# A change to a kernel

A Trainium2 kernel in raw Bass. Each change is traced through the code before it is run; then its result is given, and at the end why.

## The inputs

From the reference program:

~~~python
D_MODEL = 2048
BATCH = 1
SEQ = 256
DEPTH = 1
HEAD_DIM = 128
MIX_WIDTH = D_MODEL
N_HEADS = MIX_WIDTH // HEAD_DIM
N_HEADS_MOBA = N_HEADS // 2
N_HEADS_DIL = N_HEADS - N_HEADS_MOBA
W_MOBA = N_HEADS_MOBA * HEAD_DIM
W_DIL = N_HEADS_DIL * HEAD_DIM
QKV_SPLITS = (W_MOBA, 2 * W_MOBA, 3 * W_MOBA, 3 * W_MOBA + W_DIL, 3 * W_MOBA + 2 * W_DIL)
ROT_DIM = HEAD_DIM // 4
ROPE_THETA = 500000.0
MOBA_BLOCK = 256
MOBA_TOPK = 3
MOBA_QCHUNK = 32
DIL_PAIRS = ((128, 1), (512, 4), (2048, 16))
DIL_BLOCK = 128
D_FF = 4 * D_MODEL
CONV_WIDTH = 3
RMS_EPS = 1e-6
SCALE = HEAD_DIM ** -0.5
NEG = -1e30
kernel_name = 'hymba_moba_dilated_convffn_block'
_drawn_inputs = setup_inputs
def setup_inputs(seed: int = 0) -> dict:
    key = jax.random.key(seed)
    ks = jax.random.split(key, 14)
    f32 = jnp.float32
    def nrm(k, shape, scale):
        return jax.random.normal(k, shape, f32) * scale
    def gain(k, n):
        return 1.0 + 0.02 * jax.random.normal(k, (DEPTH, n), f32)
    return {
        'x': jax.random.normal(ks[0], (BATCH, SEQ, D_MODEL), f32),
        'positions': jnp.broadcast_to(jnp.arange(SEQ, dtype=jnp.int32), (BATCH, SEQ)),
        'attn_pre_g': gain(ks[1], D_MODEL),
        'w_qkv': nrm(ks[2], (DEPTH, D_MODEL, 3 * MIX_WIDTH), D_MODEL ** -0.5),
        'moba_out_g': gain(ks[3], W_MOBA),
        'dil_out_g': gain(ks[4], W_DIL),
        'w_o': nrm(ks[5], (DEPTH, MIX_WIDTH, D_MODEL), MIX_WIDTH ** -0.5),
        'attn_post_g': gain(ks[6], D_MODEL),
        'ffn_pre_g': gain(ks[7], D_MODEL),
        'w_gate': nrm(ks[8], (DEPTH, D_MODEL, D_FF), D_MODEL ** -0.5),
        'w_up': nrm(ks[9], (DEPTH, D_MODEL, D_FF), D_MODEL ** -0.5),
        'conv_w': nrm(ks[10], (DEPTH, CONV_WIDTH, D_FF), CONV_WIDTH ** -0.5),
        'conv_b': nrm(ks[11], (DEPTH, D_FF), 0.01),
        'w_down': nrm(ks[12], (DEPTH, D_FF, D_MODEL), D_FF ** -0.5),
        'ffn_post_g': gain(ks[13], D_MODEL),
    }
def setup_inputs(seed=0):
    import zlib
    import numpy as np
    out = dict(_drawn_inputs(seed))
    spreads = {}
    factors = {'moba_out_g': 17.632,
     'dil_out_g': 16.813,
     'attn_post_g': 3.406,
     'ffn_pre_g': 3.417,
     'conv_b': 24.02,
     'ffn_post_g': 16.659}
    for name, (base, spread) in spreads.items():
        noise = np.random.default_rng([zlib.crc32(name.encode()), seed]).standard_normal(out[name].shape)
        drawn = base * np.exp(spread * noise) if base else spread * noise
        out[name] = __import__('jax').numpy.asarray(drawn.astype(out[name].dtype))
    for name, factor in factors.items():
        out[name] = (out[name] * factor).astype(out[name].dtype)
    return out
~~~

## The kernel

This version passes the check below. Parts that the changes do not touch are left out, as marked.

~~~python
from contextlib import ExitStack
import concourse.bass as bass
from concourse import mybir
ALU = mybir.AluOpType
ACT = mybir.ActivationFunctionType
AX_X = mybir.AxisListType.X
F32 = mybir.dt.float32
F32R = mybir.dt.float32r
I32 = mybir.dt.int32
P = 128
SEQ = 256
D = 2048
# ... lines 13 to 17 left out
TT = SEQ // P
KT = D // P
FT = DFF // P
CHUNK = 512
CT = CHUNK // P
QUADS = HEADS // CT
CHUNKS_PER_GROUP = GROUP_W // CHUNK
UNIT = 1024
RING = 4
CHUNK_UNITS = KT // 2
QUAD_UNITS = 3 * CHUNK_UNITS
OUT_CHUNKS = D // CHUNK
O_START = QUADS * QUAD_UNITS
O_UNITS = OUT_CHUNKS * CHUNK_UNITS
F_START = O_START + O_UNITS
# ... lines 33 to 48 left out
class Chain:
    def __init__(self, eng, sem):
        self.eng, self.sem, self.base, self.n = eng, sem, 0, 0
    def link(self, ins):
        ins.then_inc(self.sem, 1)
        self.n += 1
    def settle(self):
        self.eng.wait_ge(self.sem, self.base + self.n)
# ... lines 57 to 65 left out
def layer_kernel(nc, x, positions, attn_pre_g, w_qkv, moba_dil_g, w_o, attn_post_g, ffn_pre_g,
                 w_gate, w_up, conv, w_down, ffn_post_g, identity, score_mask, key_count,
                 rope_cols, out):
    with ExitStack() as ctx:
        def sb(name, shape, dt=F32):
            return ctx.enter_context(nc.sbuf_tensor(name, shape, dt))
        def sem(name):
            return ctx.enter_context(nc.semaphore(name))
# ... lines 74 to 77 left out
        resid = sb("resid", [P, TT, D])
        hT = sb("hT", [P, KT, 2, SEQ], F32R)
        hT_hi, hT_lo = hT[:, :, 0, :], hT[:, :, 1, :]
        stage = [sb(f"stage{s}", [P, UNIT]) for s in range(RING)]
        w_hi = [sb(f"w_hi{s}", [P, UNIT], F32R) for s in range(RING)]
        w_lo = [sb(f"w_lo{s}", [P, UNIT], F32R) for s in range(RING)]
        ident = sb("ident", [P, P])
        ones = sb("ones", [P, P])
# ... lines 86 to 88 left out
        cols = sb("cols", [P, 3 * KT])
# ... lines 90 to 99 left out
        rms_row = sb("rms_row", [P, TT])
# ... lines 101 to 107 left out
        KIB = 1024
# ... lines 109 to 142 left out
        y_gain = place("y_gain", [P, TT, D], at=48 * KIB)
# ... lines 144 to 156 left out
        X_PARTS = ((0, 256), (256, 512), (512, 1024), (1024, 1536), (1536, 2048))
        OPENING, WARM_UP = 3, 8
        table_warm = sb("table_warm", [P, 1])
        psum = ctx.enter_context(nc.psum_tensor("psum", [P, 8 * CHUNK], F32))
        bank = [psum[:, b * CHUNK:(b + 1) * CHUNK] for b in range(8)]
        Q_BANK, V_BANK, WARM_BANK, S_BANK, O_BANK = 0, 2, 5, 6, 7
# ... lines 163 to 171 left out
        GATE_BANKS, UP_BANKS = (0, 1, 4, 5), (2, 3, 6, 7)
        SSQ_COL = KEYS
        def opening_bank(b, kk):
            return bank[(2, 3, 6, 7, 4, 5)[2 * b + kk]]
        def rows_bank(b, kk):
            return bank[UP_BANKS[kk if b == 0 else (b + 1) % 4]]
        s_x = [sem(f"x_loaded{q}") for q in range(len(X_PARTS))]
        s_open_w = [sem(f"opening_weights_left_half{n}") for n in range(OPENING)]
# ... lines 180 to 184 left out
        s_const = sem("consts_loaded")
        s_rope_in = sem("rope_inputs_loaded")
        s_post_g = sem("post_gain_rows_loaded")
        s_ffn_g = sem("ffn_gain_rows_loaded")
        s_stage = [sem(f"stage_full{s}") for s in range(RING)]
        s_hi = sem("w_hi_ready")
# ... lines 191 to 196 stand in the diff
        s_sumsq = sem("sumsq_ready")
        s_var = sem("var_ready")
        s_rms = sem("rms_ready")
        s_diag = sem("diag_ready")
        s_bc = sem("broadcast_done")
# ... lines 202 to 228 left out
        s_y_out = sem("y_evacuated")
# ... lines 230 to 247 left out
        HALF = CHUNK_UNITS // 2
# ... lines 249 to 256 left out
        def head_done(i, place):
            if isinstance(i, int) and i == 0:
                return (CHUNK_UNITS, 3 * PAIR_UNITS, CHUNK_UNITS, 4 * PAIR_UNITS)[place // 2]
# ... lines 260 to 268 left out
        def v_done(i):
            return i * QUAD_UNITS + 3 * CHUNK_UNITS
        def y_done(c):
            return O_START + o_last[c] + 1
        def gate_done(i):
# ... lines 274 to 279 stand in the diff
        qkv_rows = w_qkv.rearrange("(k p) n -> p k n", p=P)
        o_rows = w_o.rearrange("(k p) n -> p k n", p=P)
        gate_rows = w_gate.rearrange("(k p) n -> p k n", p=P)
        up_rows = w_up.rearrange("(k p) n -> p k n", p=P)
        down_rows = w_down.rearrange("(k p) n -> p k n", p=P)
        block = ctx.enter_context(nc.Block())
        @block.sync
        def _(sp):
            def load(rnd, s, src, parts):
                wait_from(sp, s_lo, 4 * rnd + s - 3)
                dst = stage[s][:, :].rearrange("p (a n) -> p a n", a=parts)
                sp.dma_start(dst, src).then_inc(s_stage[s], 16)
            def load_x(q):
                cs = slice(*X_PARTS[q])
                sp.dma_start(resid[:, :, cs], x_rows[:, :, cs]).then_inc(s_x[q], 16)
# ... lines 295 to 297 left out
            def load_quad(i):
# ... lines 299 to 302 left out
                for n in range(QUAD_UNITS):
                    rnd, s = i * (QUAD_UNITS // RING) + n // RING, n % RING
# ... lines 305 to 317 left out
                    else:
                        kp = n % CHUNK_UNITS
                        load(rnd, s, qkv_rows[:, 2 * kp:2 * kp + 2, bass.ds(at(2), CHUNK)], 2)
            def load_constants():
                sp.dma_start(cols[:, KT:2 * KT], ffn_pre_g).then_inc(s_const, 16)
                sp.dma_start(cols[:, 2 * KT:3 * KT], moba_dil_g).then_inc(s_const, 16)
# ... lines 324 to 337 left out
            def load_ffn(i):
                for n in range(F_UNITS):
                    rows = gate_rows if n < CHUNK_UNITS else up_rows
                    kp = n % CHUNK_UNITS
# ... lines 342 to 352 left out
            for t in range(TT):
                for c in (0, 2):
                    sp.wait_ge(s_res, t * OUT_CHUNKS + c + 1)
                    sp.dma_start(out_rows[:, t, c * CHUNK:(c + 1) * CHUNK],
                                 y_out[:, t, c * CHUNK:(c + 1) * CHUNK]).then_inc(s_store, 16)
            sp.wait_ge(s_store, 16 * OUT_CHUNKS * TT)
        @block.scalar
        def _(act):
            act.dma_start(cols[:, 0:KT], attn_pre_g).then_inc(s_cols, 16)
# ... lines 362 to 365 left out
            def high_part(rnd, s):
                act.wait_ge(s_stage[s], 16 * (rnd + 1))
                wait_from(act, s_used, 4 * rnd + s - 3)
                nc.scalar.copy(w_hi[s][:, :], stage[s][:, :]).then_inc(s_hi, 1)
            def opening_high_left(n):
                act.wait_ge(s_open_w[n], 16)
                nc.scalar.copy(w_hi[n][:, 0:CHUNK], stage[n][:, 0:CHUNK]).then_inc(s_open_hi, 1)
            def opening_high_right(n):
                act.wait_ge(s_stage[n], 16)
                nc.scalar.copy(w_hi[n][:, CHUNK:UNIT], stage[n][:, CHUNK:UNIT]).then_inc(s_hi, 1)
            def opening_row_high(k):
                act.wait_ge(s_open_xT, k + 1)
                kk = k % 2
                nc.scalar.activation(hT_hi[:, k, :], opening_bank(k // 2, kk)[:, kk * SEQ:(kk + 1) * SEQ],
                                     ACT.Copy, scale=cols[:, k:k + 1]).then_inc(s_hT_hi, 1)
            def residual_high(b, done, gain):
                act.wait_ge(s_xT, done + b + 1)
                for kk in range(2):
# ... lines 384 to 390 stand in the diff
            def attend(i, n, at):
                for h in range(CT):
                    g = i * CT + (h - CT)
                    if n == at[h] + 4:
                        act.wait_ge(s_max, g + 1)
                        for t, (a, b) in enumerate(((0, P), (P, KEYS))):
                            nc.scalar.activation(exps[:, a:b], masked[:, a:b], ACT.Exp, scale=SCALE,
                                                 bias=neg_max[:, t:t + 1]).then_inc(s_exp, 1)
                    if n == at[h] + 7:
                        act.wait_ge(s_pT, g + 1)
                        nc.scalar.copy(pT[:, :], bank[O_BANK][:, 0:KEYS]).then_inc(s_pT_out, 1)
                    if n == at[h] + 8:
                        act.wait_ge(s_pv, g + 1)
                        nc.scalar.copy(oT[:, bass.ds(g, 1), :],
                                       bank[O_BANK][:, 0:SEQ]).then_inc(s_o_out, 1)
                        act.wait_ge(s_sq_sum, g + 2)
                        nc.scalar.activation(o_sq[:, :], bank[O_BANK][:, 0:SEQ],
                                             ACT.Square).then_inc(s_o_out, 1)
            def head_cross(i, place):
                act.wait_ge(s_used, head_done(i, place))
# ... lines 411 to 413 left out
                nc.scalar.copy(gate_cross[place % 2][:, :],
                               bank[head_bank(i, place)][:, SEQ:2 * SEQ]).then_inc(s_qk_cross, 1)
            def v_rows(i):
                act.wait_ge(s_used, v_done(i))
                for t in range(TT):
                    nc.scalar.activation(V[:, t, :], bank[V_BANK + t][:, :], ACT.Copy,
                                         scale=rms_row[:, t:t + 1]).then_inc(s_v_out, 1)
            def mix_high(half):
                act.wait_ge(s_mix, (half + 1) * CT)
# ... lines 423 to 428 stand in the diff
                        if n == 0:
                            opening_row_high(0)
                            opening_high_left(0)
                            opening_row_high(1)
                            opening_high_right(0)
                        if 1 <= n < OPENING:
# ... lines 435 to 438 left out
                        if OPENING <= n < KT // 2:
                            residual_high(n, -OPENING, 0)
                        if OPENING - 1 <= n < KT // 2:
                            high_part((n + 1) // RING, (n + 1) % RING)
                        if n == KT // 2 - 1:
                            high_part((n + 2) // RING, (n + 2) % RING)
                        if n > KT // 2 + 1:
# ... lines 446 to 471 left out
            def y_squares(c, t, b, signal):
                wait_from(act, signal, c * TT + t)
                nc.scalar.activation(chunk_trash[:, :], bank[b][:, :], ACT.Square,
                                     accum_out=y_sumsq[:, t, c:c + 1]).then_inc(signal, 1)
            for m in range(O_UNITS):
# ... lines 477 to 482 left out
                for c in range(OUT_CHUNKS - 1):
                    if m == min(o_last[c] + 4, O_UNITS - 1):
                        act.wait_ge(s_used, y_done(c))
                        for t in range(TT):
                            y_squares(c, t, 2 * c + t, s_y_sq)
            def high_parts_ahead(n0, n1):
                for n in range(n0, n1):
                    high_part((F_START + n) // RING, n % RING)
# ... lines 491 to 502 stand in the diff
                    return
                act.wait_ge(s_used, gate_done(i))
                if not (isinstance(i, int) and i == 0 and j < 2):
                    act.wait_ge(s_gate_out, i * CT + (j - 1))
                nc.scalar.copy(gate_cross[j % 2][:, :],
                               bank[GATE_BANKS[j]][:, SEQ:2 * SEQ]).then_inc(s_gate_cross, 1)
            def up_cross_out(i, n):
# ... lines 510 to 512 left out
                act.wait_ge(s_used, up_done(i))
                if not (isinstance(i, int) and i == 0 and j < 2):
                    act.wait_ge(s_up_sum, i * CT + (j - 1))
                nc.scalar.copy(up_cross[j % 2][:, :],
                               bank[UP_BANKS[j]][:, SEQ:2 * SEQ]).then_inc(s_up_cross, 1)
            def ffn_gelu(i, n):
                j = n - 12
                if not 0 <= j < CT:
                    return
                wait_from(act, s_up_out, i * CT)
                act.wait_ge(s_conv, i * CT + j + 1)
# ... lines 524 to 540 stand in the diff
            def ffn(i):
                for n in range(F_UNITS):
                    high_part(i * (F_UNITS // RING) + F_START // RING + n // RING, n % RING)
                    up_cross_out(i - 1, n)
                    gate_cross_out(i, n)
                    ffn_gelu(i, n)
# ... lines 547 to 549 left out
            def down(i):
                for n in range(D_UNITS):
                    if n % 4 == 0:
                        kk = n // 4
                        wait_from(act, s_used, i * D_UNITS + (D_START + n - 4)
# ... lines 555 to 575 left out
            for t in range(TT):
                for c in (1, 3):
                    act.wait_ge(s_res, t * OUT_CHUNKS + c + 1)
# ... lines 579 to 581 left out
        def _(pool):
            chain = Chain(pool, s_pool)
            nc.gpsimd.memset(ones[:, :], 1.0).then_inc(s_ones, 1)
# ... lines 585 to 589 left out
            def inverse_root(k, dst=rms_row):
                pool.wait_ge(s_var, k + 1)
                nc.gpsimd.tensor_tensor(dst[:, :], var[:, :], minus_half[:, :], ALU.pow).then_inc(s_rms, 1)
            inverse_root(0)
            pool.wait_ge(s_table, 1)
            def rotate(idx, t, h):
# ... lines 596 to 600 left out
                nc.gpsimd.tensor_tensor(t[0:ROT, h, :], t[0:ROT, h, :], sh[:, :], ALU.add).then_inc(s_rope, 1)
            def add_squares(i, h, group):
# ... lines 603 to 605 left out
                nc.gpsimd.tensor_tensor(sq_sum[group][:, :], sq_sum[group][:, :], o_sq[:, :],
                                        ALU.add).then_inc(s_sq_sum, 1)
# ... lines 608 to 619 left out
            for h in range(CT):
                add_squares(QUADS, h, 1)
            inverse_root(2, group_row)
            def inverse_root_of(t, k):
                pool.wait_ge(s_var, k + 1)
                nc.gpsimd.tensor_tensor(rms_row[:, t:t + 1], var[:, t:t + 1], minus_half[:, t:t + 1],
# ... lines 626 to 631 stand in the diff
                nc.gpsimd.tensor_tensor(act_g[:, j, :], act_g[:, j, :], rms_bc[:, :],
                                        ALU.mult).then_inc(s_gelu_rms, 1)
            pool.wait_ge(s_bc_copied, 4)
            with pool.Fori(0, F_ITERS) as i:
                for j in range(CT):
                    scale_gelu(i, j)
# ... lines 638 to 640 left out
        def _(dve):
            chain = Chain(dve, s_dve)
            def low_part(rnd, s):
                dve.wait_ge(s_hi, 4 * rnd + s + 1)
                wait_from(dve, s_used, 4 * rnd + s - 3)
                nc.vector.tensor_tensor(w_lo[s][:, :], stage[s][:, :], w_hi[s][:, :].bitcast(F32),
                                        ALU.subtract).then_inc(s_lo, 1)
            def opening_low_left(n):
                dve.wait_ge(s_open_hi, n + 1)
                nc.vector.tensor_tensor(w_lo[n][:, 0:CHUNK], stage[n][:, 0:CHUNK],
                                        w_hi[n][:, 0:CHUNK].bitcast(F32), ALU.subtract).then_inc(s_open_lo, 1)
            def opening_low_right(n):
                dve.wait_ge(s_hi, n + 1)
                nc.vector.tensor_tensor(w_lo[n][:, CHUNK:UNIT], stage[n][:, CHUNK:UNIT],
                                        w_hi[n][:, CHUNK:UNIT].bitcast(F32), ALU.subtract).then_inc(s_lo, 1)
            def opening_row_low(k):
                kk = k % 2
                dve.wait_ge(s_hT_hi, k + 1)
                nc.vector.scalar_tensor_tensor(
                    out=hT_lo[:, k, :], in0=opening_bank(k // 2, kk)[:, kk * SEQ:(kk + 1) * SEQ],
                    scalar=cols[:, k:k + 1], in1=hT_hi[:, k, :].bitcast(F32),
                    op0=ALU.mult, op1=ALU.subtract).then_inc(s_hT_lo, 1)
            def residual_low(b, done, gain):
                for kk in range(2):
                    k = 2 * b + kk
                    dve.wait_ge(s_hT_hi, done + (k if b == 0 else 2 * b + 1) + 1)
                    nc.vector.scalar_tensor_tensor(
# ... lines 668 to 673 stand in the diff
            def mean_square_of(t):
                nc.vector.tensor_scalar(var[:, t:t + 1], sumsq[:, t:t + 1], 1.0 / D, EPS,
                                        ALU.mult, ALU.add).then_inc(s_var, 1)
            def mean_square(width):
                nc.vector.tensor_scalar(var[:, :], sumsq[:, :], 1.0 / width, EPS,
                                        ALU.mult, ALU.add).then_inc(s_var, 1)
            def diagonals(k, factor=rms_row):
                dve.wait_ge(s_rms, k + 1)
                for t in range(TT):
                    nc.vector.tensor_scalar(diag[:, t, :], ident[:, :], factor[:, t:t + 1], None,
                                            ALU.mult).then_inc(s_diag, 1)
            def keep_broadcast(k, dst, b):
                dve.wait_ge(s_bc, k + 1)
                nc.vector.tensor_copy(dst[:, :], bank[b][:, 0:SEQ]).then_inc(s_bc_copied, 1)
# ... lines 688 to 705 left out
            def sine_inputs():
# ... lines 707 to 711 left out
                nc.vector.tensor_scalar(cos_arg[:, :], cos_arg[:, :], -1.0, 1.5707963267948966,
                                        ALU.mult, ALU.add).then_inc(s_angle, 1)
            def sign_sines():
                dve.wait_ge(s_sin, 2)
                nc.vector.tensor_scalar(rope_sin[:, :], rope_sin[:, :], rope_c[:, 1:2], None,
                                        ALU.mult).then_inc(s_table, 1)
            def attend(i, n, at, group):
                for h in range(CT):
                    g = i * CT + (h - CT)
                    if n == at[h] + 4:
# ... lines 722 to 729 left out
                        nc.vector.tensor_scalar(neg_max[:, :], row_max[:, :], -SCALE, None,
                                                ALU.mult).then_inc(s_max, 1)
                    if n == at[h] + 5:
# ... lines 733 to 743 left out
                        for t, (a, b) in enumerate(((0, P), (P, KEYS))):
                            nc.vector.tensor_scalar(probs[:, a:b], probs[:, a:b], rden[:, t:t + 1], None,
                                                    ALU.mult).then_inc(s_prob, 1)
            def take_head(i, place):
# ... lines 748 to 750 left out
                dve.wait_ge(s_used, head_done(i, place))
                wait_from(dve, s_score, i * CT + (h - CT + 1) if not first else 0)
                if first and part == 0:
                    nc.vector.tensor_tensor(t[:, h, :], bank[Q_BANK + h // 2][:, (h % 2) * SEQ:(h % 2 + 1) * SEQ],
                                            rms_bc[:, :], ALU.mult).then_inc(left, 1)
# ... lines 756 to 783 left out
            def quad(i):
                first = isinstance(i, int) and i == 0
                last = isinstance(i, int) and i == QUADS - 1
                for n in range(QUAD_UNITS):
# ... lines 788 to 816 left out
                    if first and n == 9:
                        dve.wait_ge(s_sumsq, TT * OUT_CHUNKS)
# ... lines 819 to 844 left out
            def take_y(c, t, k):
                dve.wait_ge(s_y_sq, k + 1)
                nc.vector.tensor_tensor(y_gain[:, t, c * CHUNK:(c + 1) * CHUNK], bank[2 * c + t][:, :],
                                        post_g[:, c * CHUNK:(c + 1) * CHUNK], ALU.mult).then_inc(s_y_out, 1)
            dve.wait_ge(s_post_g, 16)
            for m in range(O_UNITS):
# ... lines 851 to 863 left out
                for c in range(OUT_CHUNKS - 1):
                    if m == min(o_last[c] + 4, O_UNITS - 1):
                        for t in range(TT):
                            take_y(c, t, c * TT + t)
            def add_y(c, t, a=0, b=CHUNK):
                cs = slice(c * CHUNK + a, c * CHUNK + b)
                nc.vector.scalar_tensor_tensor(out=resid[:, t, cs], in0=y_gain[:, t, cs],
                                               scalar=rms_row[:, t:t + 1], in1=resid[:, t, cs],
                                               op0=ALU.mult, op1=ALU.add).then_inc(s_resid, 1)
            c = OUT_CHUNKS - 1
            dve.wait_ge(s_y_sq, c * TT + 1)
            add_up(y_sumsq, 0, 1)
            mean_square_of(0)
            take_y(c, 0, c * TT)
            dve.wait_ge(s_rms, 4)
# ... lines 879 to 887 stand in the diff
            take_y(c, 1, c * TT + 1)
            dve.wait_ge(s_rms, 5)
            dve.wait_ge(s_y_out, OUT_CHUNKS * TT)
            add_y(0, 1, 0, CHUNK // 2)
            add_y(0, 1, CHUNK // 2, CHUNK)
            def take_gate(i, n):
# ... lines 894 to 900 left out
                dve.wait_ge(s_used, gate_done(i))
# ... lines 902 to 906 left out
                nc.vector.tensor_tensor(gate[:, :], bank[GATE_BANKS[j]][:, 0:SEQ], gate_cross[j % 2][:, :],
                                        ALU.add).then_inc(s_gate_out, 1)
# ... lines 909 to 916 left out
                nc.vector.scalar_tensor_tensor(out=acc[:, 2:SEQ], in0=gate[:, 0:SEQ - 2], scalar=col(0),
                                               in1=acc[:, 2:SEQ], op0=ALU.mult, op1=ALU.add).then_inc(s_conv, 1)
            def take_up(i, n):
# ... lines 920 to 922 left out
                dve.wait_ge(s_used, up_done(i))
# ... lines 924 to 927 left out
                nc.vector.tensor_tensor(up_sum[:, :], bank[UP_BANKS[j]][:, 0:SEQ], up_cross[j % 2][:, :],
                                        ALU.add).then_inc(s_up_sum, 1)
                dve.wait_ge(s_up_sum, f + 1)
                dve.wait_ge(s_gelu_rms, f + 1)
                nc.vector.tensor_tensor(aT[:, bass.ds(f, 1), :], up_sum[:, :],
                                        act_g[:, j, :], ALU.mult).then_inc(s_up_out, 1)
            for n in range(F_UNITS):
                if n < KT // 2:
                    if n == 7:
# ... lines 937 to 955 stand in the diff
                    keep_broadcast(3, rms_bc, S_BANK)
                    dve.wait_ge(s_bc_copied, 4)
                if n > KT // 2 + 1:
                    low_part((F_START + n) // RING, n % RING)
                take_gate(0, n)
            def ffn(i):
                for n in range(F_UNITS):
                    low_part(i * (F_UNITS // RING) + F_START // RING + n // RING, n % RING)
# ... lines 964 to 970 left out
            def down(i):
                for n in range(D_UNITS):
                    if n % 4 == 0:
                        kk = n // 4
                        dve.wait_ge(s_a_hi, i * 2 + kk + 1)
                        nc.vector.tensor_tensor(a_lo[kk][:, :, :], aT[:, bass.ds(i * 4 + 2 * kk, 2), :],
                                                a_hi[kk][:, :, :].bitcast(F32), ALU.subtract).then_inc(s_a_lo, 1)
# ... lines 978 to 984 left out
            def take_down(b):
                t, cs = b // OUT_CHUNKS, slice(b % OUT_CHUNKS * CHUNK, (b % OUT_CHUNKS + 1) * CHUNK)
                nc.vector.tensor_tensor(y_out[:, t, cs], bank[b][:, :], ffn_g[:, cs],
                                        ALU.mult).then_inc(s_d_out, 1)
            def finish_rows(t):
                last = (t + 1) * OUT_CHUNKS - 1
                for b in range(t * OUT_CHUNKS, last):
# ... lines 992 to 997 left out
                dve.wait_ge(s_rms, 7 + t)
                dve.wait_ge(s_d_out, last + 1)
                for c in range(OUT_CHUNKS):
                    cs = slice(c * CHUNK, (c + 1) * CHUNK)
                    nc.vector.scalar_tensor_tensor(out=y_out[:, t, cs], in0=y_out[:, t, cs],
                                                   scalar=rms_row[:, t:t + 1], in1=resid[:, t, cs],
                                                   op0=ALU.mult, op1=ALU.add).then_inc(s_res, 1)
            dve.wait_ge(s_ffn_g, 16)
            for t in range(TT):
# ... lines 1007 to 1015 stand in the diff
                    ins = nc.tensor.transpose(rows_bank(b, kk)[:, kk * SEQ + t * P:kk * SEQ + (t + 1) * P],
                                              resid[:, t, k * P:(k + 1) * P], ident[:, :])
                return ins
            def transpose_residual(b, b_done):
                if b >= 3:
                    pe.wait_ge(s_hT_lo, b_done + 2 * max(b - 4, 0) + 2)
# ... lines 1022 to 1027 stand in the diff
                    ins = nc.tensor.matmul(bank[b][:, t * P:(t + 1) * P], ones[:, :], diag[:, t, :],
                                           start=True, stop=True)
                ins.then_inc(s_bc, 1)
            def opening_transposes(k):
                kk = k % 2
                for t in range(TT):
                    ins = nc.tensor.transpose(
                        opening_bank(k // 2, kk)[:, kk * SEQ + t * P:kk * SEQ + (t + 1) * P],
                        resid[:, t, k * P:(k + 1) * P], ident[:, :])
                ins.then_inc(s_open_xT, 1)
            def opening_products(n, kk, a, b, start=False):
                for j in range(CT):
                    o = bank[Q_BANK + j // 2][:, (j % 2) * SEQ:(j % 2 + 1) * SEQ]
                    w = slice(kk * CHUNK + j * P, kk * CHUNK + (j + 1) * P)
                    ins = nc.tensor.matmul(o, a[n][:, w], b[:, 2 * n + kk, :], start=start and j % 2 == 0,
                                           stop=False, skip_group_check=True)
                return ins
            def opening_half(n, kk):
                pe.wait_ge(s_hT_hi, 2 * n + kk + 1)
                pe.wait_ge((s_open_hi, s_hi)[kk], n + 1)
                opening_products(n, kk, w_hi, hT_hi, n == 0 and kk == 0)
                pe.wait_ge((s_open_lo, s_lo)[kk], n + 1)
                opening_products(n, kk, w_lo, hT_hi)
                pe.wait_ge(s_hT_lo, 2 * n + kk + 1)
                return opening_products(n, kk, w_hi, hT_lo)
            def column_unit(rnd, s, kp, first_bank):
                pe.wait_ge(s_lo, 4 * rnd + s + 1)
                for kk in range(2):
                    k = 2 * kp + kk
                    for j in range(CT):
# ... lines 1058 to 1061 left out
                        nc.tensor.matmul(o, w_hi[s][:, w], hT_hi[:, k, :], start=False,
                                         stop=False, skip_group_check=True)
                        ins = nc.tensor.matmul(o, w_lo[s][:, w], hT_hi[:, k, :], start=False,
                                               stop=(k == KT - 1), skip_group_check=True)
                ins.then_inc(s_used, 1)
            def pair_unit(rnd, s, kq, banks):
                pe.wait_ge(s_lo, 4 * rnd + s + 1)
                for kk in range(4):
                    k = 4 * kq + kk
                    for j in range(2):
                        w = slice(kk * PAIR + j * P, kk * PAIR + (j + 1) * P)
                        nc.tensor.matmul(bank[banks[j]][:, :], w_hi[s][:, w], hT[:, k, :, :],
                                         start=(k == 0), stop=False, skip_group_check=True)
                    for j in range(2):
                        w = slice(kk * PAIR + j * P, kk * PAIR + (j + 1) * P)
                        ins = nc.tensor.matmul(bank[banks[j]][:, SEQ:2 * SEQ], w_lo[s][:, w],
# ... lines 1078 to 1089 stand in the diff
                            nc.tensor.matmul(bank[banks[j]][:, :], w_hi[s][:, w], hT[:, k, :, :],
                                             start=(k == 0), stop=False, skip_group_check=True)
                        for j in range(j0, j0 + 2):
                            w = slice(kk * CHUNK + j * P, kk * CHUNK + (j + 1) * P)
# ... lines 1094 to 1099 stand in the diff
                for kk in range(2):
                    k = 2 * kp + kk
                    w = slice(kk * CHUNK, (kk + 1) * CHUNK)
                    for t in tiles:
                        ts = slice(t * P, (t + 1) * P)
                        o = bank[banks + t][:, :]
                        nc.tensor.matmul(o, lo[:, k, ts], w_hi[s][:, w], start=(k == 0), stop=False,
                                         skip_group_check=True)
                        nc.tensor.matmul(o, hi[:, k, ts], w_lo[s][:, w], start=False, stop=False,
                                         skip_group_check=True)
                        ins = nc.tensor.matmul(o, hi[:, k, ts], w_hi[s][:, w], start=False, stop=last and kk == 1,
                                               skip_group_check=True)
                if TT - 1 in tiles:
                    ins.then_inc(s_used, 1)
                return ins
            def group_squares(g):
                pe.wait_ge(s_sq_sum, (g + 1) * GROUP_HEADS + 2)
                for t in range(TT):
                    ins = nc.tensor.matmul(bank[O_BANK][:, SSQ_COL + t:SSQ_COL + t + 1],
                                           sq_sum[g][:, t * P:(t + 1) * P], ones[:, 0:1],
                                           start=True, stop=True)
                ins.then_inc(s_ssq, 1)
            def attend(i, n, at):
# ... lines 1123 to 1135 left out
                for h in range(CT):
# ... lines 1137 to 1145 left out
                    if n == at[h] + 3:
                        pe.wait_ge(s_prob, 2 * g + 2)
                        for j in range(3):
                            ins = nc.tensor.transpose(bank[O_BANK][:, j * P:(j + 1) * P],
                                                      probs[:, j * P:(j + 1) * P], ident[:, :])
                        ins.then_inc(s_pT, 1)
# ... lines 1152 to 1154 left out
            def quad(i):
                first = isinstance(i, int) and i == 0
                last = isinstance(i, int) and i == QUADS - 1
                for n in range(QUAD_UNITS):
                    rnd, s, kp = i * (QUAD_UNITS // RING) + n // RING, n % RING, n % CHUNK_UNITS
                    if first and n < OPENING:
# ... lines 1161 to 1167 left out
                        opening_half(n, 1).then_inc(s_used, 1)
                    if first and OPENING <= n < KT // 2:
                        pe.wait_ge(s_hT_lo, 2 * n + 2)
# ... lines 1171 to 1180 left out
                    if n == 2 * CHUNK_UNITS:
                        if first:
                            pe.wait_ge(s_hT_lo, KT)
# ... lines 1184 to 1220 left out
            for m, (c, kp) in enumerate(o_units[:-HALF]):
# ... lines 1222 to 1227 left out
                if m == GROUP_B_AT + HALF // 2:
# ... lines 1229 to 1231 left out
                row_unit((O_START + m) // RING, m % RING, kp, 2 * c, mixT_hi, mixT_lo, m == o_last[c])
                attend(QUADS, m, ATTEND_TAIL)
                if m == GROUP_AT:
                    group_squares(1)
                if m == GROUP_AT + 1:
                    broadcast(2, S_BANK)
            for t in range(TT):
                for m in range(O_UNITS - HALF, O_UNITS):
# ... lines 1240 to 1276 stand in the diff
            ffn(0)
            with pe.Fori(1, F_ITERS) as i:
                ffn(i)
            def down_rows_of(n, t, first, cols=range(2)):
                kk, half, s, k = n // 4, n % 4 // 2, n % RING, n % 2
                ts = slice(t * P, (t + 1) * P)
                for a, w in ((a_lo, w_hi), (a_hi, w_lo), (a_hi, w_hi)):
                    for c in cols:
                        ins = nc.tensor.matmul(
                            bank[t * OUT_CHUNKS + 2 * half + c], a[kk][:, k, ts],
                            w[s][:, c * CHUNK:(c + 1) * CHUNK],
                            start=(first and n in (0, 2) and a is a_lo), stop=False, skip_group_check=True)
                return ins
            def down(i):
                first = isinstance(i, int) and i == 0
                for n in range(D_UNITS):
# ... lines 1293 to 1299 left out
                    pe.wait_ge(s_lo, i * D_UNITS + (D_START + n + 1))
                    for t in range(TT):
                        ins = down_rows_of(n, t, first)
                    ins.then_inc(s_used, 1)
# ... lines 1304 to 1307 left out
            for n in range(RING):
                pe.wait_ge(s_a_lo, i * 2 + 1)
                pe.wait_ge(s_lo, i * D_UNITS + (D_START + n + 1))
                for t in range(TT):
                    ins = down_rows_of(n, t, False)
                ins.then_inc(s_used, 1)
            for t in range(TT):
                for half in range(2):
                    for c in range(2):
                        for n in (RING + 2 * half, RING + 2 * half + 1):
                            if t == 0:
                                pe.wait_ge(s_a_lo, i * 2 + 2)
                                pe.wait_ge(s_lo, i * D_UNITS + (D_START + n + 1))
                            ins = down_rows_of(n, t, False, (c,))
                        ins.then_inc(s_down, 1)
# ... lines 1323 to 1337 left out
    return np.eye(P, dtype=np.float32), mask, count.astype(np.float32), rope
# ... lines 1339 to 1371 left out
~~~

## The check

Each version is built for the chip and then run in the instruction-level simulator with its race detector on. The run must end, and the outputs must be finite and agree with the reference within bounds. A version can fail by a data race, a semaphore race, a deadlock, NaN or inf, wrong values, a read of memory that it has not written, or a refusal by the build. The simulator fills memory that was never written with NaN and refuses most reads of bytes that still belong to an earlier tile. The race detector takes semaphore waits and drains, with what follows from them, as order. Queue order serves between TensorE's matmuls and transposes, except in the row-tile case below; on another engine it does not order a compute instruction's write after an earlier compute instruction's read, whatever the distance. It also counts as data races, when nothing orders them, two engines on one PSUM bank and 32-partition quadrant, reads included; two matmuls from different row tiles of one tiling mode into one bank and quadrant; and two Pool instructions in which different Q7 cores both read or both write the same 16 partitions, the cores being counted from each operand's start partition. A wait on an engine's compute instruction covers its earlier compute instructions. Most reads of SBUF or PSUM bytes last written under another tensor's name are refused, padding included.

## Change 1, to the kernel above

~~~diff
--- before.py
+++ after.py
@@ -191,6 +191,10 @@
         s_lo = sem("w_lo_ready")
         s_used = sem("unit_used")
         s_xT = sem("resid_transposed")
+        s_resid_far = sem("far_chunks_updated")
+        s_front_xT = sem("front_k_tiles_transposed")
+        s_front_hi = sem("front_hT_hi_ready")
+        s_front_lo = sem("front_hT_lo_ready")
         s_hT_hi = sem("hT_hi_ready")
         s_hT_lo = sem("hT_lo_ready")
         s_resid = sem("resid_updated")
@@ -274,6 +278,9 @@
             return i * F_UNITS + (F_START + CHUNK_UNITS)
         def up_done(i):
             return i * F_UNITS + (F_START + F_UNITS)
+        FRONT = 4
+        def resid_done(c, t):
+            return 1 + 2 * t if c == 0 else 2 + 2 * c + t
         DOWN_DONE = D_START + D_ITERS * D_UNITS
         x_rows = x.rearrange("(t p) d -> p t d", p=P)
         out_rows = out.rearrange("(t p) d -> p t d", p=P)
@@ -384,7 +391,17 @@
                     k = 2 * b + kk
                     nc.scalar.activation(hT_hi[:, k, :], rows_bank(b, kk)[:, kk * SEQ:(kk + 1) * SEQ],
                                          ACT.Copy, scale=cols[:, gain + k:gain + k + 1]).then_inc(s_hT_hi, 1)
+            def front_row_high(t, k):
+                b, kk = k // 2, k % 2
+                act.wait_ge(s_front_xT, 2 * t + b + 1)
+                cs = slice(kk * SEQ + t * P, kk * SEQ + (t + 1) * P)
+                nc.scalar.activation(hT_hi[:, k, t * P:(t + 1) * P], rows_bank(b, kk)[:, cs],
+                                     ACT.Copy, scale=cols[:, KT + k:KT + k + 1]).then_inc(s_front_hi, 1)
             def residual_sumsq(t, c):
+                if resid_waits[0] and c < 2:
+                    act.wait_ge(s_resid, resid_done(c, t))
+                elif resid_waits[0]:
+                    act.wait_ge(s_resid_far, (c - 2) * TT + t + 1)
                 cs = slice(c * CHUNK, (c + 1) * CHUNK)
                 nc.scalar.activation(trash[:, t, cs], resid[:, t, cs], ACT.Square,
                                      accum_out=x_sumsq[:, t, c:c + 1]).then_inc(s_sumsq, 1)
@@ -423,6 +440,7 @@
                 nc.scalar.copy(mixT_hi[:, half * CT:(half + 1) * CT, :],
                                oT[:, half * CT:(half + 1) * CT, :]).then_inc(s_mix_hi, 1)
             act.wait_ge(s_cols, 16)
+            resid_waits = [False]
             def quad(i):
                 for n in range(QUAD_UNITS):
                     if isinstance(i, int) and i == 0:
@@ -491,12 +509,15 @@
             c = OUT_CHUNKS - 1
             act.wait_ge(s_y_first, 1)
             y_squares(c, 0, 2 * c, s_y_sq)
-            high_parts_ahead(0, RING - 1)
+            high_parts_ahead(0, 2)
+            for k in range(FRONT):
+                front_row_high(0, k)
             act.wait_ge(s_used, y_done(c))
             y_squares(c, 1, 2 * c + 1, s_y_sq)
-            for k in range(2):
-                act.wait_ge(s_resid, k + 1)
-                residual_sumsq(0, k)
+            high_parts_ahead(2, RING - 1)
+            for k in range(FRONT):
+                front_row_high(1, k)
+            resid_waits[0] = True
             def gate_cross_out(i, n):
                 j = n - 11
                 if not 0 <= j < CT:
@@ -524,17 +545,16 @@
                 nc.scalar.activation(act_g[:, j, :], conv_acc[j % 2][:, :],
                                      ACT.Gelu_apprx_tanh).then_inc(s_gelu, 1)
             for n in range(F_UNITS):
-                if n < KT // 2:
-                    residual_high(n, KT // 2 - OPENING, KT)
+                if FRONT // 2 <= n < KT // 2:
+                    residual_high(n, KT // 2 - OPENING - FRONT // 2, KT)
                 if n == 1:
                     high_parts_ahead(RING - 1, RING)
                 if 2 <= n < KT // 2:
                     high_parts_ahead(n + 2, n + 3)
                 if n > KT // 2 + 1:
                     high_parts_ahead(n, n + 1)
-                if 1 <= n <= 6:
-                    t, k = ((0, 2), (0, 3), (1, 0), (1, 1), (1, 2), (1, 3))[n - 1]
-                    act.wait_ge(s_resid, (k + 1, OUT_CHUNKS + k + 2)[t])
+                for t, k in ((), ((0, 0), (1, 0)), ((0, 1), (1, 1)), (), ((0, 2), (1, 2)), (),
+                             ((0, 3), (1, 3)))[n] if n < 7 else ():
                     residual_sumsq(t, k)
                 gate_cross_out(0, n)
                 ffn_gelu(0, n)
@@ -626,6 +646,14 @@
                                         ALU.pow).then_inc(s_rms, 1)
             inverse_root_of(0, 3)
             inverse_root_of(1, 4)
+            pool.wait_ge(s_rms, 5)
+            for c in (2, 3):
+                for t in range(TT):
+                    pool.wait_ge(s_y_out, c * TT + t + 1)
+                    cs = slice(c * CHUNK, (c + 1) * CHUNK)
+                    nc.gpsimd.scalar_tensor_tensor(out=resid[:, t, cs], in0=y_gain[:, t, cs],
+                                                   scalar=rms_row[:, t:t + 1], in1=resid[:, t, cs],
+                                                   op0=ALU.mult, op1=ALU.add).then_inc(s_resid_far, 1)
             inverse_root(5)
             def scale_gelu(i, j):
                 pool.wait_ge(s_gelu, i * CT + j + 1)
@@ -668,6 +696,14 @@
                         out=hT_lo[:, k, :], in0=rows_bank(b, kk)[:, kk * SEQ:(kk + 1) * SEQ],
                         scalar=cols[:, gain + k:gain + k + 1], in1=hT_hi[:, k, :].bitcast(F32),
                         op0=ALU.mult, op1=ALU.subtract).then_inc(s_hT_lo, 1)
+            def front_row_low(t, k):
+                b, kk = k // 2, k % 2
+                dve.wait_ge(s_front_hi, t * FRONT + (k if b == 0 else FRONT - 1) + 1)
+                cs, ts = slice(kk * SEQ + t * P, kk * SEQ + (t + 1) * P), slice(t * P, (t + 1) * P)
+                nc.vector.scalar_tensor_tensor(
+                    out=hT_lo[:, k, ts], in0=rows_bank(b, kk)[:, cs],
+                    scalar=cols[:, KT + k:KT + k + 1], in1=hT_hi[:, k, ts].bitcast(F32),
+                    op0=ALU.mult, op1=ALU.subtract).then_inc(s_front_lo, 1)
             def add_up(parts, t0=0, t1=TT):
                 chain.link(nc.vector.tensor_reduce(sumsq[:, t0:t1], parts[:, t0:t1, :], AX_X, ALU.add))
                 chain.settle()
@@ -879,9 +915,9 @@
             dve.wait_ge(s_y_out, c * TT + 1)
             add_y(0, 0)
             low_part(F_START // RING, 0)
-            add_y(1, 0)
-            add_y(2, 0)
-            add_y(3, 0)
+            low_part(F_START // RING, 1)
+            for k in range(FRONT):
+                front_row_low(0, k)
             dve.wait_ge(s_y_sq, OUT_CHUNKS * TT)
             add_up(y_sumsq, 1, 2)
             mean_square_of(1)
@@ -937,19 +973,20 @@
                         dve.wait_ge(s_sumsq, 2 * TT * OUT_CHUNKS)
                         add_up(x_sumsq)
                         mean_square(D)
-                    residual_low(n, KT, KT)
+                    if n >= FRONT // 2:
+                        residual_low(n, KT - FRONT, KT)
                     if n == 7:
                         diagonals(5)
                         low_part((F_START + n + 2) // RING, (n + 2) % RING)
                     if n == 0:
-                        low_part(F_START // RING, 1)
+                        for k in range(FRONT):
+                            front_row_low(1, k)
+                        add_y(1, 0)
                         add_y(1, 1)
                     if n == 1:
                         low_part(F_START // RING, 2)
+                    if n == 2:
                         low_part(F_START // RING, RING - 1)
-                        add_y(2, 1)
-                    if n == 2:
-                        add_y(3, 1)
                     if 2 <= n < 7:
                         low_part((F_START + n + 2) // RING, (n + 2) % RING)
                 if n == 9:
@@ -1007,9 +1044,9 @@
                 finish_rows(t)
         @block.tensor
         def _(pe):
-            def stay_warm(products):
+            def stay_warm(products, b=WARM_BANK):
                 for _ in range(products):
-                    nc.tensor.matmul(bank[WARM_BANK][:, 0:P], ones[:, :], ones[:, :], start=True, stop=True)
+                    nc.tensor.matmul(bank[b][:, 3 * P:4 * P], ones[:, :], ones[:, :], start=True, stop=True)
             def transpose_rows(b, t):
                 for kk in range(2):
                     k = 2 * b + kk
@@ -1022,6 +1059,8 @@
                 for t in range(TT):
                     ins = transpose_rows(b, t)
                 ins.then_inc(s_xT, 1)
+            def front_transposes(t, b):
+                transpose_rows(b, t).then_inc(s_front_xT, 1)
             def broadcast(k, b):
                 pe.wait_ge(s_diag, (k + 1) * TT)
                 for t in range(TT):
@@ -1078,12 +1117,10 @@
                                                hT_hi[:, k, :], start=False, stop=(k == KT - 1),
                                                skip_group_check=True)
                 ins.then_inc(s_used, 1)
-            def split_unit(rnd, s, kp, banks, opening=False):
+            def split_unit(rnd, s, kp, banks):
                 pe.wait_ge(s_lo, 4 * rnd + s + 1)
                 for kk in range(2):
                     k = 2 * kp + kk
-                    if opening:
-                        pe.wait_ge(s_hT_lo, KT + k + 1)
                     for j0 in range(0, CT, 2):
                         for j in range(j0, j0 + 2):
                             w = slice(kk * CHUNK + j * P, kk * CHUNK + (j + 1) * P)
@@ -1094,6 +1131,26 @@
                             ins = nc.tensor.matmul(bank[banks[j]][:, SEQ:2 * SEQ], w_lo[s][:, w],
                                                    hT_hi[:, k, :], start=False, stop=(k == KT - 1),
                                                    skip_group_check=True)
+                ins.then_inc(s_used, 1)
+            def front_wide(n, t):
+                pe.wait_ge(s_hi, F_START + n + 1)
+                ts = slice(t * P, (t + 1) * P)
+                for kk in range(2):
+                    k = 2 * n + kk
+                    pe.wait_ge(s_front_lo, t * FRONT + k + 1)
+                    for j in range(CT):
+                        o = bank[GATE_BANKS[j]].rearrange("p (a n) -> p a n", a=2)[:, :, ts]
+                        nc.tensor.matmul(o, w_hi[n][:, kk * CHUNK + j * P:kk * CHUNK + (j + 1) * P],
+                                         hT[:, k, :, ts], start=(k == 0 and t == 0), stop=False,
+                                         skip_group_check=True)
+            def front_narrow(n):
+                pe.wait_ge(s_lo, F_START + n + 1)
+                for kk in range(2):
+                    for j in range(CT):
+                        ins = nc.tensor.matmul(bank[GATE_BANKS[j]][:, SEQ:2 * SEQ],
+                                               w_lo[n][:, kk * CHUNK + j * P:kk * CHUNK + (j + 1) * P],
+                                               hT_hi[:, 2 * n + kk, :], start=False, stop=False,
+                                               skip_group_check=True)
                 ins.then_inc(s_used, 1)
             def row_unit(rnd, s, kp, banks, hi, lo, last, tiles=range(TT)):
                 pe.wait_ge(s_lo, 4 * rnd + s + 1)
@@ -1240,37 +1297,49 @@
                     c, kp = o_units[m]
                     ins = row_unit((O_START + m) // RING, m % RING, kp, 2 * c, mixT_hi, mixT_lo,
                                    m == o_last[c], (t,))
+                    if t == 1 and m == O_UNITS - HALF + 1:
+                        pe.wait_ge(s_y_out, OUT_CHUNKS * TT - 1)
+                        pe.wait_ge(s_resid, resid_done(0, 0))
+                        for b in range(FRONT // 2):
+                            front_transposes(0, b)
                 if t == 0:
                     ins.then_inc(s_y_first, 1)
-            pe.wait_ge(s_resid, 1)
-            for b in range(2):
-                transpose_rows(b, 0)
-            stay_warm(7)
-            for b in range(2):
-                pe.wait_ge(s_resid, OUT_CHUNKS + 1 + b)
-                transpose_rows(b, 1).then_inc(s_xT, 1)
-            stay_warm(4)
+            for n in range(FRONT // 2):
+                front_wide(n, 0)
+            stay_warm(2, UP_BANKS[0])
+            for b in range(FRONT // 2):
+                pe.wait_ge(s_resid, resid_done(0, 1) - 1 + b)
+                front_transposes(1, b)
+            stay_warm(3, UP_BANKS[0])
             def transpose_updated(b):
-                pe.wait_ge(s_resid, OUT_CHUNKS + b // 2 + 2)
-                transpose_residual(b, KT)
+                if b < 4:
+                    pe.wait_ge(s_resid, resid_done(b // 2, 1))
+                else:
+                    pe.wait_ge(s_resid_far, (b // 2 - 2) * TT + TT)
+                transpose_residual(b, KT - FRONT)
+            for n in range(FRONT // 2):
+                front_wide(n, 1)
+                front_narrow(n)
+                if n == 0:
+                    pe.wait_ge(s_y_out, OUT_CHUNKS * TT)
+                transpose_updated(n + 2)
             def ffn(i):
                 first = isinstance(i, int) and i == 0
                 for n in range(F_UNITS):
-                    if first and 0 < n < KT // 2:
-                        pe.wait_ge(s_hT_lo, KT + 2 * n + 2)
+                    if first and n < FRONT // 2:
+                        continue
+                    if first and n < KT // 2:
+                        pe.wait_ge(s_hT_lo, KT - FRONT + 2 * n + 2)
                     if not first and n == 0:
                         pe.wait_ge(s_gate_out, i * CT)
                     if first and n == CHUNK_UNITS:
-                        pe.wait_ge(s_hT_lo, 2 * KT)
+                        pe.wait_ge(s_hT_lo, 2 * KT - FRONT)
                         pe.wait_ge(s_bc_copied, 4)
                     if not first and n == CHUNK_UNITS:
                         pe.wait_ge(s_up_sum, i * CT)
                     split_unit(i * (F_UNITS // RING) + F_START // RING + n // RING, n % RING,
-                               n % CHUNK_UNITS, (GATE_BANKS, UP_BANKS)[n // CHUNK_UNITS],
-                               first and n == 0)
+                               n % CHUNK_UNITS, (GATE_BANKS, UP_BANKS)[n // CHUNK_UNITS])
                     if first and n < 6:
-                        if n == 0:
-                            pe.wait_ge(s_y_out, OUT_CHUNKS * TT)
                         transpose_updated(n + 2)
                     if first and n == 6:
                         broadcast(3, S_BANK)
~~~

### Trace

1. Hunks in order.
- Semaphores `s_resid_far`, `s_front_xT`, `s_front_hi`, `s_front_lo` are added.
- `FRONT = 4` and `resid_done` are added.
- ACT: `front_row_high` reads `rows_bank` and writes `hT_hi`. `residual_sumsq` gains waits behind `resid_waits`. The tail order changes and `residual_high` runs for n = 2..7.
- Pool: four `scalar_tensor_tensor` update `resid` chunks 2 and 3 from `y_gain` and `rms_row`.
- DVE: `front_row_low` is added. The `add_y` calls for chunks 2 and 3 go, and `low_part` calls move.
- PE: `stay_warm` takes a bank and writes columns 384:512. `front_transposes`, `front_wide` and `front_narrow` are added, transposes enter the t = 1 half of the last chunk, and `ffn(0)` skips n = 0, 1.

2. `s_resid` counts. DVE increments at `add_y(0, 0)` = 1, the two halves of (0,1) = 2 and 3, `add_y(1, 0)` = 4, `add_y(1, 1)` = 5. `resid_done(0,0)` = 1, (0,1) = 3, (1,0) = 4, (1,1) = 5, so they agree. `front_transposes(1, b)` waits `resid_done(0, 1) - 1 + b` = 2 and 3. Block b reads columns 256b..256b+255, which are those halves.

3. Pool updates. `s_y_out` reaches c*2+t+1 after `take_y(c, t)`, since the last calls give 7 and 8. The waits are 5, 6, 7, 8. `pool.wait_ge(s_rms, 5)` covers both `inverse_root_of` results in `rms_row`. All operands are SBUF, so Pool's lack of a PSUM port does not matter; whether the builder takes this opcode on Pool, the Trainium skill does not say. Later `inverse_root(5)` overwrites `rms_row`: it waits `s_var`, which follows DVE's `s_sumsq` wait of 16, which follows ACT's `s_resid_far` waits up to 4. The write is therefore after Pool's reads.

4. First front transposes. `rows_bank(0,0)` = bank 2, `rows_bank(0,1)` = bank 3, `rows_bank(1,kk)` = `UP_BANKS[2]` = bank 6. The t = 1 accumulation of chunk 3 is in bank 7, so no overlap there. Are banks 2, 3 and 6 still being read? `pe.wait_ge(s_y_out, OUT_CHUNKS * TT - 1)` is 7, which is `take_y(3, 0)` on bank 6 and all earlier ones. `take_y` itself waits `s_y_sq`, so the ACT reads are covered too.

5. Can PE stall there for ever? `s_resid` 1 needs `s_rms` 4, from Pool after `s_var`, from DVE after `s_y_sq` 7, from ACT after `s_y_first`, which was raised at the end of t = 0. ACT next does `high_parts_ahead(0, 2)`, needing `s_used` F_START-3 and F_START-2. The second is the increment for m = O_UNITS-HALF+1 with HALF = 4, issued just before PE's stop. No cycle.

6. The t = 0 front rows. ACT waits `s_front_xT` 1 then 2. DVE's `front_row_low(0, k)` waits `s_front_hi` 1, 2, 4, 4; the last two hold DVE off bank 6 until ACT has finished both of its reads there. `front_wide(0, 0)` and `front_wide(1, 0)` wait `s_front_lo` 1, 2, 3, 4.

7. `front_wide` starts banks 0, 1, 4, 5 with `start=(k == 0 and t == 0)`. Those were evacuated by `s_y_out` 6. On the PSUM page's zero-region rule this clears the whole bank; t = 1, k = 0 then finds its own columns' bits clear and overwrites. `front_narrow` adds to columns 256:512 after both t halves have been written there for that n. The sums are complete, and n = 2..7 continues with `stop` at the end.

8. First `stay_warm(2, UP_BANKS[0])`: bank 2, columns 384:512. Is anyone reading bank 2? The preceding `front_wide(1, 0)` waited `s_front_lo` 4, so all eight t = 0 reads are over. Closed by that wait.

9. Second round. PE issues:
`pe.wait_ge(s_resid, resid_done(0, 1) - 1 + b)` and `front_transposes(1, b)` for b = 0, 1, then `stay_warm(3, UP_BANKS[0])`.
For b = 0 the transposes write bank 2 columns 128:256 and bank 3 columns 384:512, then raise `s_front_xT` to 3. For b = 1 PE waits `s_resid` 3, writes bank 6, and raises `s_front_xT` to 4. Then three matmuls with `start=True` write bank 2, columns 384:512, all partitions.

ACT meanwhile is in `for k in range(FRONT): front_row_high(1, k)`. For k = 0 it waits `2 * t + b + 1` = 3 and reads `rows_bank(0, 0)` columns 128:256, which is bank 2. Does anything order this read against the three warm matmuls?
- PE side: between raising `s_front_xT` 3 and the warm matmuls, PE waits only `s_resid` 3. That is DVE's `add_y(0, 1, CHUNK // 2, CHUNK)`, which waits `s_rms`, `s_y_out` and `s_y_sq`; none of these follows `front_row_high(1, 0)`.
- ACT side: its wait of 3 was met by a transpose issued before the warm matmuls. The earlier `high_parts_ahead(2, RING - 1)` waits only on row units. Nothing puts the read after the warm matmuls.
So ACT's read and PE's writes share bank 2 and all four quadrants with no order. The columns differ, but the PSUM page says a collision is by bank and quadrant, not by address.

10. The same for DVE. `front_row_low(1, 0)` waits `s_front_hi` 5, i.e. ACT's k = 0, and reads bank 2. It too has no order with the warm matmuls; PE's next wait on `s_front_lo` is in `front_wide(0, 1)`, which comes after `stay_warm(3, ...)`. Second instance of the same fault. In the earlier version the warm bank was 5, which held no rows being read.

11. Remaining places. `transpose_updated(2)` goes to bank 7 after `s_y_out` 8. b = 3, 4, 5 go to banks 2, 3, 6. Their `s_hT_lo` targets of 14, 14, 16 lie at or below the 16 already reached, but `front_wide(0, 1)` and `front_wide(1, 1)` cover the row reads: b = 3 follows both, as do b = 4 and 5. b = 6 on bank 7 waits 12+4+2 = 18, which is residual block 2 done; b = 7 on bank 2 waits 20, block 3 done. `residual_high(2, 3, KT)` waits `s_xT` 6, the first after five opening ones. `residual_low(2, 12, KT)` waits `s_hT_hi` 18. These counts hold.

12. Overlays of `y_gain` and `trash` stand in left-out lines; they cannot be judged and are not needed here.

13. Weighing. Bank 2 is written by PE's second warm-up and read by ACT (and DVE) in the same window, with no semaphore between them on any schedule; the detector should report a PSUM bank conflict. Values would stay right, since the columns are disjoint, and no deadlock appears. The only earlier failure possible would be a build refusal of the Pool instruction, for which the printed lines give no ground. The forecast is a data race.

Verdict before the run: it fails with a data race (chance of passing: 5 in 100).

### Result

The version was refused by the build.

~~~text
ValueError: I-2204: Engine Pool is invalid for TensorScalarPtr instruction. Must be DVE. A scalar_tensor_tensor runs only on the Vector engine (DVE), and the compiler refuses the program. Use nc.vector.scalar_tensor_tensor
  line 1438, in kernel: layer_kernel(nc, *args)
  line 601, in layer_kernel: @block.gpsimd
  line 654, in _: nc.gpsimd.scalar_tensor_tensor(out=resid[:, t, cs], in0=y_gain[:, t, cs],
~~~

## Trying a fix

The build refuses `nc.gpsimd.scalar_tensor_tensor` in Pool's loop over chunks 2 and 3: message I-2204 allows that instruction on DVE only. Change 1 moved the fused multiply-add there unchanged. A repair must split it. Pool already runs `tensor_tensor` with `ALU.add`, so it can keep the residual update, while ACT multiplies `y_gain` by `rms_row` in its printed `ACT.Copy` form. Multiplying on DVE would return work that the change removed. A new semaphore must order the two halves.

Step 9's bank 2 conflict is also real and would show next. `stay_warm(3, UP_BANKS[0])` needs a bank without readers. Bank 7 is free: `s_resid` 3 follows DVE's wait for `s_y_out` 8, hence both last reads of that bank.

~~~diff
--- before.py
+++ after.py
@@ -193,4 +193,5 @@
         s_xT = sem("resid_transposed")
         s_resid_far = sem("far_chunks_updated")
+        s_y_scaled = sem("far_chunks_scaled")
         s_front_xT = sem("front_k_tiles_transposed")
         s_front_hi = sem("front_hT_hi_ready")
@@ -518,4 +519,13 @@
             for k in range(FRONT):
                 front_row_high(1, k)
+            def scale_far(c, t):
+                cs = slice(c * CHUNK, (c + 1) * CHUNK)
+                act.wait_ge(s_y_out, c * TT + t + 1)
+                nc.scalar.activation(y_gain[:, t, cs], y_gain[:, t, cs], ACT.Copy,
+                                     scale=rms_row[:, t:t + 1]).then_inc(s_y_scaled, 1)
+            act.wait_ge(s_rms, 5)
+            for far in (2, 3):
+                for t in range(TT):
+                    scale_far(far, t)
             resid_waits[0] = True
             def gate_cross_out(i, n):
@@ -650,9 +660,8 @@
             for c in (2, 3):
                 for t in range(TT):
-                    pool.wait_ge(s_y_out, c * TT + t + 1)
+                    pool.wait_ge(s_y_scaled, (c - 2) * TT + t + 1)
                     cs = slice(c * CHUNK, (c + 1) * CHUNK)
-                    nc.gpsimd.scalar_tensor_tensor(out=resid[:, t, cs], in0=y_gain[:, t, cs],
-                                                   scalar=rms_row[:, t:t + 1], in1=resid[:, t, cs],
-                                                   op0=ALU.mult, op1=ALU.add).then_inc(s_resid_far, 1)
+                    nc.gpsimd.tensor_tensor(resid[:, t, cs], y_gain[:, t, cs], resid[:, t, cs],
+                                            ALU.add).then_inc(s_resid_far, 1)
             inverse_root(5)
             def scale_gelu(i, j):
@@ -1311,5 +1320,5 @@
                 pe.wait_ge(s_resid, resid_done(0, 1) - 1 + b)
                 front_transposes(1, b)
-            stay_warm(3, UP_BANKS[0])
+            stay_warm(3, UP_BANKS[3])
             def transpose_updated(b):
                 if b < 4:
~~~

Pool keeps only an add, and its waits of 1 to 4 match ACT's four increments. ACT scales after `s_rms` 5 and `s_y_out` 5 to 8, none of which waits on the scaling, so no cycle arises. `inverse_root(5)` still follows ACT's reads of `rms_row`. The second warm-up now has a bank without readers. The remaining risk lies in left-out lines: overlays of `y_gain` or `hT`, and `stay_warm` calls whose columns moved. Chance of passing: 77 in 100.

The patched version passed the check.

The run confirms that the build takes the split update and that the check finds no race; it does not prove the warm-up hunk, which no run tested alone, and the patched version was not run on a chip. The patch cures the fault for the check. Pool keeps the add, but gives up the multiply: ACT now runs four more activations before its next loop. The words "A repair must split it" are too strict: the build's message also allows the whole instruction on `nc.vector`, and the split is needed only to keep the add on Pool. The overlays of `y_gain` stood in left-out lines.

## Why change 1 failed

The deciding rule is the build's own: a `scalar_tensor_tensor` runs only on the Vector engine. Before the change `add_y` met it by issuing these updates through `nc.vector`.

The second fault falls under the PSUM page of the Trainium skill and the check's own rule: two engines on one bank and 32-partition quadrant conflict even at disjoint columns. `WARM_BANK` had kept the tail's warm-up products off the banks that hold transposed rows.

On a chip. The build refuses this version, so no program exists and nothing reaches a chip.

The trace in hindsight. Step 3 is where it went wrong. It settled the operand memories, left open "whether the builder takes this opcode on Pool" and moved on; step 13 then dismissed a refusal, for which it saw "no ground". A refusal comes before anything the race detector can report. The printed code gave a hint: every other printed `scalar_tensor_tensor` is on `nc.vector`, while Pool's printed arithmetic is `nc.gpsimd.tensor_tensor`.

The bank 2 conflict of steps 9 and 10 follows from the printed lines, but no run showed it, since the build stopped first. Step 9's remark that `high_parts_ahead(2, RING - 1)` "waits only on row units" is inexact: `high_part` also waits `s_stage[s]` for the weight load, and the printed `load` waits only on `s_lo`, so the step's conclusion stands. In the patched version the second warm-up writes `UP_BANKS[3]`, bank 7, which `front_row_high` and `front_row_low` do not read. The first warm-up stays on bank 2, which is safe by the wait that step 8 names.

Step 13's remark that "Values would stay right, since the columns are disjoint" is unsupported for a chip: the PSUM page says that disjoint columns of one bank and quadrant still collide, and that colliding reads mostly return wrong data.

To carry over. When a change moves work to another engine, settle first whether that engine may run each opcode at all; here `scalar_tensor_tensor` is Vector-only by the build's own message. Do this before tracing semaphores, since a refusal by the build precedes any race.
